# A change to a kernel

A Trainium2 kernel in Tile for eight cores. Each change is traced through the code before it is run; then its result is given, and at the end why.

## The inputs

From the reference program:

~~~python
D_MODEL = 1024
BATCH = 1
SEQ = 256
DEPTH = 2
N_HEADS = 16
HEAD_DIM = D_MODEL // N_HEADS
N_MIXERS = 2
DILATED_GROUPS = ((128, 1), (512, 4), (2048, 16))
N_DIL_GROUPS = len(DILATED_GROUPS)
N_KV_HEADS = 4
Q_PER_KV = N_HEADS // N_KV_HEADS
Q_BLOCK = 128
GRID_W = 64
ROPE_THETA = 10000.0
D_FF = (7 * D_MODEL) // 2
N_EXPERTS = 8
TOP_K = 2
N_MOD = 6
EPS = 1e-6
NEG_INF = -1e30
kernel_name = 'hybrid_dilated_axial_moe_encoder'
_drawn_inputs = setup_float32
def setup_float32(seed: int = 0) -> dict:
    key = jax.random.key(0)
    ks = jax.random.split(key, 18)
    f32 = jnp.float32
    D = D_MODEL
    def nrm(k, shape, fan_in):
        return jax.random.normal(k, shape, f32) * (fan_in ** -0.5)
    return {
        'x': jax.random.normal(ks[0], (BATCH, SEQ, D), f32),
        'c': jax.random.normal(ks[1], (BATCH, D), f32),
        'mod_w': nrm(ks[2], (DEPTH, D, N_MOD * D), D),
        'mod_b': 0.02 * jax.random.normal(ks[3], (DEPTH, N_MOD * D), f32),
        'norm_g': 1.0 + 0.02 * jax.random.normal(ks[4], (DEPTH, 4, D), f32),
        'l0_w_in': nrm(ks[5], (D, N_DIL_GROUPS * 3 * D), D),
        'l0_w_out': nrm(ks[6], (D, D), D),
        'l0_ffn_w_gate': nrm(ks[7], (D, D_FF), D),
        'l0_ffn_w_up': nrm(ks[8], (D, D_FF), D),
        'l0_ffn_w_down': nrm(ks[9], (D_FF, D), D_FF),
        'l1_w_in': nrm(ks[10], (D, D + 2 * N_KV_HEADS * HEAD_DIM), D),
        'l1_q_norm_g': 1.0 + 0.02 * jax.random.normal(ks[11], (HEAD_DIM,), f32),
        'l1_k_norm_g': 1.0 + 0.02 * jax.random.normal(ks[12], (HEAD_DIM,), f32),
        'l1_w_out': nrm(ks[13], (D, D), D),
        'l1_router_w': nrm(ks[14], (D, N_EXPERTS), D),
        'l1_exp_w_gate': nrm(ks[15], (N_EXPERTS, D, D_FF), D),
        'l1_exp_w_up': nrm(ks[16], (N_EXPERTS, D, D_FF), D),
        'l1_exp_w_down': nrm(ks[17], (N_EXPERTS, D_FF, D), D_FF),
    }
def setup_float32(seed=0):
    import zlib
    import numpy as np
    out = dict(_drawn_inputs(seed))
    spreads = {}
    factors = {'l1_q_norm_g': 3.654, 'l1_k_norm_g': 3.653}
    for name, (base, spread) in spreads.items():
        noise = np.random.default_rng([zlib.crc32(name.encode()), seed]).standard_normal(out[name].shape)
        drawn = base * np.exp(spread * noise) if base else spread * noise
        out[name] = __import__('jax').numpy.asarray(drawn.astype(out[name].dtype))
    for name, factor in factors.items():
        out[name] = (out[name] * factor).astype(out[name].dtype)
    return out
def setup_inputs():
    return {k: jnp.asarray(v).astype(jnp.bfloat16) for k, v in setup_float32(0).items()}
~~~

## The kernel

This version passes the check below. Parts that the changes do not touch are left out, as marked.

~~~python
import numpy as np
import concourse.bass as bass
from concourse import mybir
from concourse.dve_ops import TENSOR_MUL_SAT
F32, F16, BF = mybir.dt.float32, mybir.dt.float16, mybir.dt.bfloat16
AF = mybir.ActivationFunctionType
ALU = mybir.AluOpType
AX = mybir.AxisListType
RG = [list(range(8))]
D, T, DFF, FS = 1024, 256, 3584, 448
EPS = 1e-6
PERM = np.array([2 * (p % 128) + p // 128 for p in range(256)])
def input_shard_spec():
    ax = ("core_a", "core_b", "hbm")
    return {
        "l0_ffn_w_gate": (None, ax),
        "l0_ffn_w_up": (None, ax),
        "l0_ffn_w_down": (ax, None),
        "l1_exp_w_gate": (None, None, ax),
        "l1_exp_w_up": (None, None, ax),
        "l1_exp_w_down": (None, ax, None),
    }
def _tables():
# ... lines 24 to 27 left out
    for qt in range(2):
# ... lines 29 to 33 left out
        ):
            d = np.abs(q - k[None, :])
            ok = (d <= win) & (d % dil == 0)
            dist[qt, :, lo:lo + len(k)] = np.where(ok, d, 1e30)
    slopes = np.exp2(-8.0 * np.arange(1, 17) / 16).astype(np.float32)
    nsl = np.zeros((8, 128, 2), np.float32)
# ... lines 40 to 62 left out
def kernel(tc, ins, outs):
# ... lines 64 to 71 left out
    def act(**kw):
        i = nc.scalar.activation(**kw)
        if table["load"] is not None:
            tc.add_manual_dep(i.ins, table["load"].ins.name, order_dep, reason="table")
        table["last"] = i
        return i
    def use_table(name):
        i = nc.scalar.preload_act_table_set(name)
        if table["last"] is not None:
            tc.add_manual_dep(i.ins, table["last"].ins.name, order_dep, reason="table")
        table["load"] = i
    def after(i, j):
        tc.add_manual_dep(i.ins, j.ins.name, order_dep, reason="order")
        return i
    def gated(i, j):
        tc.add_manual_dep(i.ins, j.ins.name, sync_dep, reason="gate")
        return i
    wq, plan, depth = [], [], [4]
    def wdma(out, in_, gate=None):
        i = nc.sync.dma_start(out=out, in_=in_)
        if len(wq) >= depth[0]:
            tc.add_manual_dep(i.ins, wq[-depth[0]].ins.name, sync_dep, reason="pace")
        if gate is not None:
            tc.add_manual_dep(i.ins, gate.ins.name, sync_dep, reason="gate")
        wq.append(i)
        return i
    def emit(n, gate=None):
        while n and plan:
            n -= 1
            p = plan.pop(0)
            if callable(p):
                p = p()
                plan[0:0] = p[1:]
                p = p[0]
            wdma(*p, gate=gate)
# ... lines 107 to 114 left out
    ):
        def pa(shape, dt=F32):
            return psa.tile(shape, dt, name="pa", tag="pa")
        def pb(shape, dt=F32):
            return psb.tile(shape, dt, name="pb", tag="pb")
        def exchange(out, in_, pattern, gather):
            with tc.collective(replica_groups=RG, shared_outs=[out], sems=1) as cc:
                (recv,) = cc.sems
                kw = {"repeat": pattern} if gather else {"rearrange": pattern}
                inc = cc.remote_dma_broadcast_einops(out, in_, remote_sem=recv, **kw)
                cc.wait_inc(recv, inc, acquire=[out])
        use_table("natural_log_exp_and_others")
        rowsA = cst.tile([128, 128], BF, name="rowsA")
        rowsB = cst.tile([128, 128], BF, name="rowsB")
        ident = cst.tile([128, 128], F16, name="ident_s")
# ... lines 130 to 133 left out
        modw0 = wts.tile([128, 8, 256], BF, name="modw0", tag="w")
        wdma(modw0[:], ins["mod_w"][0].rearrange("(k p) n -> p k n", p=128)[:, :, bass.ds(pid * 256, 256)])
        early = wts.tile([128, 9216], BF, name="early", tag="w")
# ... lines 137 to 144 left out
        nsl = cst.tile([128, 2], F32, name="nsl_s")
        sel = cst.tile([128, 2, 32], BF, name="sel_s")
        win = wts.tile([128, 9, 8, 128], BF, name="win", tag="w")
        wv = ins["l0_w_in"].rearrange("(k p) n -> p k n", p=128)
        wdma(win[:, 0], wv[:, :, bass.ds(pid * 128, 128)])
        rem = cst.tile([128, 4, 1024], BF, name="rem")
        big = cst.tile([128, 6144], BF, name="big")
        onesb = cst.tile([128, 128], BF, name="onesb")
        nc.vector.memset(onesb[:], 1.0)
        blk1 = cst.tile([128, 128], BF, name="blk1")
        nc.vector.memset(blk1[:], 0.0)
        nc.vector.memset(blk1[0:64, 0:64], 1.0)
        nc.vector.memset(blk1[64:128, 64:128], 1.0)
        epst = cst.tile([128, 1], F32, name="epst")
        nc.vector.memset(epst[:], EPS)
        eps64 = cst.tile([128, 1], F32, name="eps64")
        nc.vector.memset(eps64[:], 64 * EPS)
        zero = cst.tile([128, 128], BF, name="zero")
        nc.gpsimd.memset(zero[:], 0.0)
        ones16 = cst.tile([128, 128], F16, name="ones16")
        nc.vector.memset(ones16[:], 1.0)
        identb = cst.tile([128, 128], BF, name="identb")
        nc.vector.tensor_copy(identb[:], ident[:])
        made = {}
        vA = cst.tile([128, 104], F32, name="vA")
        p = pa([128, 104])
        nc.tensor.matmul(p[:, 96:104], lhsT=rowsA[96:104, :], rhs=ident[96:104, 96:104], start=True, stop=True)
        cT = cst.tile([128, 8], F32, name="cT")
        nc.vector.tensor_copy(cT[:], p[:, 96:104])
        cact = cst.tile([128, 8], F16, name="cact")
        ex = wrk.tile([128, 8], F32, name="ex")
# ... lines 176 to 179 left out
        def modmm(w, nb, name):
            ps = pa([128, nb])
            for b in range(nb):
                for k in range(8):
                    made["mm"] = nc.tensor.matmul(ps[:, b:b + 1], lhsT=w[:, k, b * 128:(b + 1) * 128],
                                                  rhs=cact[:, k:k + 1], start=(k == 0), stop=(k == 7))
                    if "op" in made:
                        after(made["mm"], made["op"])
            loc = cst.tile([128, nb], F32, name=name + "l")
            made["m"] = nc.vector.tensor_copy(loc[:], ps[:])
            return loc[:]
        def modall(nb, name):
            return cst.tile([128, 8, nb], F32, name=name)
# ... lines 193 to 204 left out
        vB = cst.tile([128, 64], F32, name="vB")
# ... lines 206 to 209 left out
        cs = cst.tile([128, 2, 256], F16, name="cs_s")
        rot = cst.tile([128, 128], F16, name="rot_s")
        tri = cst.tile([128, 640], F16, name="tri_s")
        iota = tri[:, 128:640]
        rw = cst.tile([128, 8, 8], BF, name="rw")
        rowsC = cst.tile([2, 128], BF, name="rowsC")
        def addmb(src, nb, off, name):
            out = cst.tile([128, nb], F32, name=name)
            nc.vector.tensor_tensor(out=out[:], in0=src[:].rearrange("p r b -> p (r b)"), in1=vA[:, off:off + nb],
                                    op=ALU.add)
            return out
        def scale1(sc, g, name):
            out = cst.tile([128, 8], F32, name=name)
            made[name] = nc.vector.scalar_tensor_tensor(out=out[:], in0=sc, scalar=1.0, in1=g, op0=ALU.add, op1=ALU.mult)
            return out
        def prod(a, b, name):
            out = cst.tile([128, 8], F32, name=name)
            nc.vector.tensor_tensor(out=out[:], in0=a, in1=b, op=ALU.mult)
            return out
# ... lines 229 to 231 left out
        ps = pb([128, 512])
        for _ in range(6):
            after(nc.tensor.matmul(ps[:], lhsT=zero[:], rhs=modw0[:, 0:2].rearrange("p k n -> p (k n)"), start=True,
                                   stop=True), made["mm"])
        xT = cst.tile([128, 8, 32], F32, name="xT")
        diag = cst.tile([128, 2, 128], F16, name="diag")
        for q in range(2):
            junk = wrk.tile([128, 1024], BF, name="junk", tag="ms")
            ssq = wrk.tile([128, 1], F32, name="ssq")
            if q == 0:
                after(act(out=junk[:], in_=xb[:, q], func=AF.Square, accum_out=ssq[:]), made["ex"])
            else:
                after(nc.vector.tensor_tensor_reduce(out=junk[:], in0=xb[:, q], in1=xb[:, q], scale=1.0, scalar=0.0,
                                                     op0=ALU.mult, op1=ALU.add, accum_out=ssq[:]), made["m"])
            act(out=ssq[:], in_=ssq[:], func=AF.Ln, scale=1.0 / D, bias=epst[:])
# ... lines 247 to 268 left out
        tc.add_manual_dep(i.ins, made["A1"].ins.name, sync_dep, reason="after the first exchange")
        qk = cst.tile([128, 2, 3, 256], F16, name="qk")
# ... lines 271 to 280 left out
        W = {}
        def wo_rows(l):
            return ins[f"l{l}_w_out"][bass.ds(pid * 128, 128)]
        def plan_modw1():
            t = wts.tile([128, 5120], BF, name="modw1", tag="w")
            W["modw1"] = m = t[:, 0:4096].rearrange("p (k n) -> p k n", k=8)
            W["wo0"] = wo = t[:, 4096:5120]
            return [(m[:, 2 * j:2 * j + 2], mwv[0, :, 2 * j:2 * j + 2, bass.ds(pid * 512 + 2048, 512)])
                    for j in range(4)] + [(wo, wo_rows(0))]
        def plan_mid():
            t = wts.tile([128, 9216], BF, name="mid", tag="w")
            W["wo1"] = wo = t[:, 8192:9216]
            W["l1w"] = l1w = t[:, 0:2048].rearrange("p (k n) -> p k n", k=8)
            W["modw2"] = m = t[:, 2048:8192].rearrange("p (k n) -> p k n", k=8)
            l1v = ins["l1_w_in"].rearrange("(k p) n -> p k n", p=128)
            pid2 = nc.sync.snap(pid // 2)
            return [(m[:, 2 * j:2 * j + 2], mwv[1, :, 2 * j:2 * j + 2, bass.ds(pid * 768, 768)]) for j in range(4)] + [
                (l1w[:, :, 0:128], l1v[:, :, bass.ds(pid * 128, 128)]),
                (l1w[:, :, 128:192], l1v[:, :, bass.ds(pid2 * 64 + 1024, 64)]),
                (l1w[:, :, 192:256], l1v[:, :, bass.ds(pid2 * 64 + 1280, 64)]),
                (wo, wo_rows(1)),
            ]
        def plan_ffn(g, u, d, name, rems):
            def f():
                t = wts.tile([128, 10240], BF, name=name, tag="w")
# ... lines 306 to 310 left out
                    for k in range(0, 8, 2):
                        out.append((gu[:, k:k + 2, 448 * j:448 * j + 448],
                                    src.rearrange("(k p) f -> p k f", p=128)[:, k:k + 2]))
                for c in range(3):
                    out.append((dn[:, c], d[128 * c:128 * c + 128]))
                for dd, slot, half in rems:
                    out.append((rem[64 * half:64 * half + 64, slot], dd[384:448]))
                return out
            return f
        def plan_expert(e):
            dd = ins["l1_exp_w_down"]
            return plan_ffn(ins["l1_exp_w_gate"][e], ins["l1_exp_w_up"][e], dd[e], f"e{e}",
                            [(dd[e + i], e // 2, i) for i in range(2)] if e % 2 == 0 else [])
        def plan_moe():
            W["moe"] = wts.tile([128, 10240], BF, name="moe", tag="w")
            return plan_expert(5)()
        plan += [plan_modw1,
                 plan_ffn(ins["l0_ffn_w_gate"], ins["l0_ffn_w_up"], ins["l0_ffn_w_down"], "ffn0",
                          [(ins["l0_ffn_w_down"], 3, 0)]),
                 plan_mid] + [plan_expert(e) for e in range(5)] + [plan_moe, plan_expert(6), plan_expert(7)]
        emit(9)
        gated(nc.sync.dma_start(out=cs[:], in_=cs_d[:, :, :]), made["qk"])
        gated(nc.sync.dma_start(out=rot[:], in_=rot_d[:, :]), made["qk"])
        gated(nc.sync.dma_start(out=tri[:], in_=tri_d[:, :]), made["qk"])
        gated(nc.sync.dma_start(out=rw[:], in_=ins["l1_router_w"].rearrange("(k p) e -> p k e", p=128)), made["qk"])
        for j, nm in enumerate(("l1_q_norm_g", "l1_k_norm_g")):
            for hh in range(2):
                gated(nc.sync.dma_start(out=rowsC[j:j + 1, 64 * hh:64 * hh + 64],
                                        in_=ins[nm].rearrange("(o d) -> o d", o=1)), made["qk"])
        def expsum(src, neg, P, scale):
            den = wrk4.tile([128, 1], F32, name="den")
            act(out=P, in_=src, func=AF.Exp, scale=scale, bias=neg, accum_out=den[:])
            return den
        def pv(Ps, dens, O, vs):
            tps, pts = [], []
            for (q, h, hs, qs), P, den in zip(units, Ps, dens):
                n = len(vs(h, q))
                dg = wrk4.tile([128, 128], F16, name="dg")
                nc.vector.reciprocal(out=den[:], in_=den[:])
                made["dg"] = nc.vector.tensor_scalar(out=dg[:], in0=ident[:], scalar1=den[:], scalar2=None, op0=ALU.mult)
                tp = pa([128, n, 128])
                for i in range(n):
                    nc.tensor.matmul(tp[:, i], lhsT=P[:, i * 128:(i + 1) * 128], rhs=dg[:], start=True, stop=True)
                tps.append(tp)
                if len(tps) % 2:
                    continue
                for tp in tps[-2:]:
                    pt = wrk4.tile([128, n, 128], F16, name="pt")
                    if len(pts) % 2:
                        nc.scalar.copy(pt[:], tp[:])
                    else:
                        after(nc.vector.tensor_copy(pt[:], tp[:]), made["dg"])
                    pts.append(pt)
            for (q, h, hs, qs), pt in zip(units, pts):
                for i, v in enumerate(vs(h, q)):
                    made["pv"] = nc.tensor.matmul(O[hs, qs], lhsT=v, rhs=pt[:, i], start=(i == 0),
                                                  stop=(i == len(vs(h, q)) - 1), skip_group_check=True)
        units = [(q, h, slice(64 * h, 64 * h + 64), slice(128 * q, 128 * q + 128)) for q in range(2) for h in range(2)]
        Ss, Ps, dens = [], [], []
        for q, h, hs, qs in units:
            S = pa([128, 512])
            nc.tensor.matmul(S[:, 0:256], lhsT=qk[hs, 0, 0, qs], rhs=qk[hs, 1, 0, :], start=True, stop=True)
            for g in (1, 2):
                nc.tensor.matmul(S[:, 128 + 128 * g:256 + 128 * g], lhsT=qk[hs, 0, g, qs], rhs=qk[hs, 1, g, qs],
                                 start=True, stop=True)
            Ss.append(S)
        for (q, h, hs, qs), S in zip(units, Ss):
            ms = wrk.tile([128, 512], F32, name="ms", tag="ms")
            neg = wrk4.tile([128, 1], F32, name="neg")
            nc.vector.tensor_tensor_reduce(out=ms[:], in0=S[:], in1=bias[:, h, q], scale=-1.0, scalar=3.0e38,
                                           op0=ALU.add, op1=ALU.min, accum_out=neg[:])
            P = wrk4.tile([128, 512], F16, name="P")
            dens.append(expsum(ms[:], neg[:], P[:], -1.0))
            Ps.append(P)
        vt = cst.tile([128, 2, 3, 128], F16, name="vt")
# ... lines 386 to 393 left out
        O = pb([128, 256])
        hsl = lambda h: slice(64 * h, 64 * h + 64)
        pv(Ps, dens, O, lambda h, q: [vt[:, 0, 0, hsl(h)], vt[:, 1, 0, hsl(h)], vt[:, q, 1, hsl(h)], vt[:, q, 2, hsl(h)]])
        oT = cst.tile([128, 256], F16, name="oT0", tag="oT")
        made["oT"] = nc.vector.tensor_copy(oT[:], O[:])
        GG = [[None] * 2, [None] * 2]
        AA = [[None] * 2, [None] * 2]
        BB = [[None] * 2, [None] * 2]
        m2 = modall(4, "m2a")
        def mod0():
            mv = addmb(m2, 32, 16, "mv2")
            GG[0][0] = prod(mv[:, 0:8], ng(0, 1), "GG00")
            BB[0][1] = mv[:, 8:16]
            AA[0][1] = scale1(mv[:, 16:24], ng(0, 2), "AA01")
            GG[0][1] = prod(mv[:, 24:32], ng(0, 3), "GG01")
        def bck(v):
            return v.unsqueeze(2).broadcast_to([128, 8, 32])
        def bct(v):
            return v.unsqueeze(1).broadcast_to([128, 8, 32])
        def rstd(src, between=None):
            sq = wrk.tile([128, 8, 32], BF, name="sq")
            act(out=sq[:], in_=src, func=AF.Square)
            if between is not None:
                between()
            ss = pb([128, 32])
            for m in range(8):
                nc.tensor.matmul(ss[:], lhsT=onesb[:], rhs=sq[:, m], start=(m == 0), stop=(m == 7))
            rs = wrk.tile([128, 32], F32, name="rs")
            act(out=rs[:], in_=ss[:], func=AF.Ln, scale=1.0 / D, bias=epst[:])
            act(out=rs[:], in_=rs[:], func=AF.Exp, scale=-0.5)
            return rs
        def residual(yps, gg, out=None):
            t = wrk.tile([128, 8, 32], F32, name="rt", tag="rt")
            rs = rstd(yps, lambda: nc.vector.tensor_tensor(out=t[:], in0=yps, in1=bck(gg), op=ALU.mult))
            nc.vector.tensor_tensor(out=t[:], in0=t[:], in1=bct(rs[:]), op=ALU.mult)
            nc.vector.tensor_tensor(out=xT[:] if out is None else out, in0=xT[:], in1=t[:], op=ALU.add)
        def modulated(a, b, name):
            u = wrk.tile([128, 8, 32], F32, name="u", tag="u")
            nc.vector.tensor_tensor(out=u[:], in0=xT[:], in1=bck(a), op=ALU.mult)
            rs = rstd(xT[:])
            nc.vector.tensor_tensor(out=u[:], in0=u[:], in1=bct(rs[:]), op=ALU.mult)
            h = cst.tile([128, 8, 32], F16, name=name + "l")
            made["h"] = nc.vector.tensor_tensor(out=h[:], in0=u[:], in1=bck(b), op=ALU.add)
            return h
        Hv = big[:, 0:2048].bitcast(F16).rearrange("p (r k t) -> p r k t", r=8, k=8)
        def modulate_gather(a, b, name):
            h = modulated(a, b, name)
            exchange(Hv, h[:], "R p k t -> S p R k t", True)
            return Hv
        def reduce_scatter(make, halves=False, extra=None):
            yb = big[:, 2048:4096].bitcast(F16).rearrange("p (x s m t) -> p x s m t", x=2, s=8, m=4)
            yr = big[:, 4096:6144].bitcast(F16).rearrange("p (x r f) -> p x r f", x=2, r=8)
            with tc.collective(replica_groups=RG, shared_outs=[yr[:, 0], yr[:, 1]] + ([extra[0][:]] if extra else []),
                               sems=3) as cc:
                for x in range(2):
                    for i in range(2):
                        ps = make(2 * x + i)
                        for j in range(2):
                            src, dst = ps[:, j], yb[:, x, :, 2 * i + j, :]
                            if halves:
                                src = src.rearrange("p (h s t) -> p s h t", h=2, s=8)
                                dst = dst.rearrange("p s (h t) -> p s h t", h=2)
                            else:
                                src = src.rearrange("p (s t) -> p s t", s=8)
                            made["y"] = (nc.scalar.copy if j else nc.vector.tensor_copy)(dst, src)
                    inc = cc.remote_dma_broadcast_einops(yr[:, x], yb[:, x].rearrange("p s m t -> p s (m t)"),
                                                         remote_sem=cc.sems[x], rearrange="R p S f -> S p R f")
                if extra is not None:
                    cc.remote_dma_broadcast_einops(extra[0][:], extra[1](), remote_sem=cc.sems[2],
                                                   repeat="R p b -> S p R b")
                for x in range(2):
                    cc.wait_inc(cc.sems[x], inc, acquire=[yr[:, x]])
                if extra is not None:
                    cc.wait_inc(cc.sems[2], inc, acquire=[extra[0][:]])
            if extra is not None:
                extra[2]()
            y = pa([128, 8, 32])
            for x in range(2):
                for r in range(8):
                    nc.tensor.matmul(y[:, 4 * x:4 * x + 4].rearrange("p m t -> p (m t)"), lhsT=ident[:], rhs=yr[:, x, r],
                                     start=(r == 0), stop=(r == 7))
            return y
        def outproj(oT, wo, extra=None):
            def make(i):
                ps = pb([128, 2, 256])
                for j in range(2):
                    m = 2 * i + j
                    made["op"] = nc.tensor.matmul(ps[:, j], lhsT=wo[:, m * 128:(m + 1) * 128], rhs=oT[:], start=True,
                                                  stop=True)
                return ps
            return reduce_scatter(make, extra=extra)
        def warm(n):
            ps = pb([128, 512])
            for _ in range(n):
                nc.tensor.matmul(ps[:], lhsT=zero[:], rhs=iota.bitcast(BF), start=True, stop=True)
        y = outproj(oT, W["wo0"], (m2, lambda: modmm(W["modw1"], 4, "m2"), mod0))
        ps = pb([128, 8, 32])
        for k in range(8):
            for q in range(2):
                after(nc.tensor.matmul(ps[:, k], lhsT=xb[:, q, k * 128:(k + 1) * 128], rhs=sel[:, q],
                                       start=(q == 0), stop=(q == 1)), made["op"])
        nc.vector.tensor_copy(xT[:], ps[:])
        emit(8, made["y"])
        residual(y[:], GG[0][0][:])
        H = modulate_gather(AA[0][1][:], BB[0][1], "H0")
        emit(21, made["h"])
        warm(10)
        use_table("silu_and_others")
        def gate_up(gu, rhs, at, half, s, bank, pe=None, ac=None, ve=None, outer=False):
            pe = pe or (lambda a: a.rearrange("p (r t) -> p r t", r=8))
            ac = ac or (lambda a: a)
            ch = {}
            for i in range(4):
                b = bank(i)
                ch[2 * i], ch[2 * i + 1] = b[:, 0], b[:, 1]
            def chunks(*cs):
                for ks in ([(k, k + 1) for k in range(0, 8, 2)] if outer else [range(8)]):
                    for c in cs:
                        for k in ks:
                            nc.tensor.matmul(pe(ch[c]), lhsT=gu[:, k, c * 128:(c + 1) * 128], rhs=rhs(k),
                                             start=(k == 0 and (c % 2 == 0 or not outer)), stop=(k == 7),
                                             skip_group_check=outer)
            def silu(c):
                pn = 128 if c < 3 else 64
                act(out=ac(s[0:pn, c]), in_=ac(ch[c][0:pn]), func=AF.Silu)
            def mult(f0):
                c, lo = f0 // 128, f0 % 128
                u, ul = 3 + (f0 + 64) // 128, (f0 + 64) % 128
                ol = 64 * half if c == 3 else lo
                o, a, b = at[ol:ol + 64, c], s[lo:lo + 64, c], ch[u][ul:ul + 64]
                if ve is None:
                    nc.vector.tensor_tensor(out=o, in0=a, in1=b, op=ALU.mult)
                else:
                    nc.vector.custom_op(TENSOR_MUL_SAT, out=ve(o), in0=ve(a), in1=ve(b), s0=3.0e38, s1=-3.0e38)
# ... lines 528 to 547 left out
        vC = cst.tile([128, 2], F32, name="vC")
        p = pa([128, 2])
        nc.tensor.matmul(p[:], lhsT=rowsC[:, :], rhs=ident[0:2, 0:2], start=True, stop=True)
        nc.vector.tensor_copy(vC[:], p[:])
        cosg = cst.tile([128, 2, 256], F16, name="cosg")
        rotg = cst.tile([128, 2, 128], F16, name="rotg")
        for j in range(2):
            nc.gpsimd.tensor_scalar(out=cosg[:, j], in0=cs[:, 0], scalar1=vC[:, j:j + 1], scalar2=None, op0=ALU.mult)
            nc.gpsimd.tensor_scalar(out=rotg[:, j], in0=rot[:], scalar1=vC[:, j:j + 1], scalar2=None, op0=ALU.mult)
        sv = [cst.tile([128, 4, 256], BF, name="sv0")[:],
              qk[:].bitcast(BF).rearrange("p a g n -> p (a g n)")[:, 0:1024].rearrange("p (c n) -> p c n", c=4)]
        at = wrk.tile([128, 4, 256], BF, name="at", tag="ms")
        nc.gpsimd.memset(at[64:128, 3], 0.0)
        gu0, dn0 = W["ffn0"]
        gate_up(gu0, lambda k: H[:, :, k, :], at, 0, sv[0], lambda i: pa([128, 2, 256]))
        use_table("natural_log_exp_and_others")
        m3 = modall(6, "m3a")
        def mod1():
            mv = addmb(m3, 48, 48, "mv3")
            BB[1][0] = mv[:, 0:8]
            AA[1][0] = scale1(mv[:, 8:16], ng(1, 0), "AA10")
            GG[1][0] = prod(mv[:, 16:24], ng(1, 1), "GG10")
            BB[1][1] = mv[:, 24:32]
            AA[1][1] = scale1(mv[:, 32:40], ng(1, 2), "AA11")
            GG[1][1] = prod(mv[:, 40:48], ng(1, 3), "GG11")
        def ffn_down(i):
            ps = pb([128, 2, 256])
            for j in range(2):
                m = 2 * i + j
                for f in range(4):
                    w = dn0[:, f] if f < 3 else rem[:, 3]
                    nc.tensor.matmul(ps[:, j], lhsT=w[:, m * 128:(m + 1) * 128], rhs=at[:, f],
                                     start=(f == 0), stop=(f == 3))
            return ps
        y = reduce_scatter(ffn_down, extra=(m3, lambda: modmm(W["modw2"], 6, "m3"), mod1))
        emit(7, made["y"])
        residual(y[:], GG[0][1][:])
        H = modulate_gather(AA[1][0][:], BB[1][0], "H1")
        emit(20, made["h"])
        warm(9)
        qr = cst.tile([128, 256], F16, name="qr")
        k2 = cst.tile([128, 256], F16, name="k2")
        vT = cst.tile([128, 256], F16, name="vT")
        rsq = cst.tile([128, 2, 2], F32, name="rsq")
        for j in (1, 0):
            pn = 128 if j == 0 else 64
            ps = pa([128, 256])
            for k in range(8):
                nc.tensor.matmul(ps[:].rearrange("p (r t) -> p r t", r=8),
                                 lhsT=W["l1w"][:, k, 128 * j:128 * j + 128], rhs=H[:, :, k, :],
                                 start=(k == 0), stop=(k == 7))
            raw = wrk.tile([128, 256], F16, name="raw")
            nc.scalar.copy(raw[0:pn], ps[0:pn])
            sq = wrk.tile([128, 256], BF, name="sq1")
            act(out=sq[0:pn], in_=ps[0:pn], func=AF.Square)
            rq = pb([128, 256])
            nc.tensor.matmul(rq[0:pn], lhsT=rotg[0:pn, j, 0:pn], rhs=raw[0:pn], start=True, stop=True)
            if j:
                ss = pb([128, 256])
                nc.tensor.matmul(ss[0:pn], lhsT=blk1[0:pn, 0:pn], rhs=sq[0:pn], start=True, stop=True)
                rs = wrk.tile([128, 256], F32, name="rs1", tag="ms")
                act(out=rs[0:pn], in_=ss[0:pn], func=AF.Ln, scale=1.0 / 64, bias=epst[0:pn])
                act(out=rs[0:pn], in_=rs[0:pn], func=AF.Exp, scale=-0.5)
                nc.vector.tensor_copy(vT[64:128], ps[64:128])
            else:
                ss = pb([128, 2, 2])
                for q in range(2):
                    nc.tensor.matmul(ss[:, q], lhsT=sq[:, q * 128:(q + 1) * 128], rhs=blk1[:, 0:128:64], start=True,
                                     stop=True)
                act(out=rsq[:], in_=ss[:], func=AF.Ln, bias=eps64[:])
                act(out=rsq[:], in_=rsq[:], func=AF.Exp, scale=-0.5)
            t1 = wrk.tile([128, 256], F32, name="t1", tag="rt")
            nc.vector.tensor_tensor(out=t1[0:pn], in0=raw[0:pn], in1=cosg[0:pn, j], op=ALU.mult)
            t2 = wrk.tile([128, 256], F32, name="t2", tag="u")
            nc.vector.tensor_tensor(out=t2[0:pn], in0=rq[0:pn], in1=cs[0:pn, 1], op=ALU.mult)
            if j:
                nc.vector.tensor_tensor(out=t1[0:pn], in0=t1[0:pn], in1=t2[0:pn], op=ALU.add)
                nc.vector.tensor_tensor(out=k2[0:pn], in0=t1[0:pn], in1=rs[0:pn], op=ALU.mult)
                nc.scalar.copy(k2[64:128], k2[0:64])
            else:
                nc.vector.tensor_tensor(out=qr[:], in0=t1[:], in1=t2[:], op=ALU.add)
        Ss, Ps, dens, negs = [], [], [], []
        for q, h, hs, qs in units:
            S = pa([128, 256])
            nc.tensor.matmul(S[:], lhsT=qr[hs, qs], rhs=k2[hs, :], start=True, stop=True)
            Ss.append(S)
        for (q, h, hs, qs), S in zip(units, Ss):
            neg = wrk4.tile([128, 1], F32, name="neg")
            nc.vector.tensor_reduce(out=neg[:], in_=S[:], axis=AX.X, op=ALU.max, negate=True)
            nc.vector.tensor_tensor(out=neg[:], in0=neg[:], in1=rsq[:, q, h:h + 1], op=ALU.mult)
            P = wrk4.tile([128, 512], F16, name="P")
            dens.append(expsum(S[:], neg[:], P[:, 0:256], rsq[:, q, h:h + 1]))
            Ps.append(P)
        v1 = cst.tile([128, 2, 64], F16, name="v1")
        ps = pb([128, 2, 64], F16)
        for q in range(2):
            nc.tensor.transpose(ps[:, q], vT[64:128, q * 128:(q + 1) * 128], ident[64:128, 64:128])
        nc.scalar.copy(v1[:], ps[:])
        O = pb([128, 256])
        pv(Ps, dens, O, lambda h, q: [v1[:, 0], v1[:, 1]])
        oT = cst.tile([128, 256], F16, name="oT1", tag="oT")
        nc.vector.tensor_copy(oT[:], O[:])
        y = outproj(oT, W["wo1"])
        emit(10, made["y"])
        residual(y[:], GG[1][0][:])
        h2 = modulated(AA[1][1][:], BB[1][1], "H2")
        lg = pb([32, 8])
        for k in range(8):
            nc.tensor.matmul(lg[:], lhsT=h2[:, k], rhs=rw[:, k], start=(k == 0), stop=(k == 7))
        tr = pa([32, 1024], F16)
        for k in range(8):
            nc.tensor.transpose(tr[:, k * 128:(k + 1) * 128], h2[:, k], ident[:])
        pay = cst.tile([32, 32], F16, name="pay")
        top = wrk.tile([32, 8], F32, name="top")
        nc.vector.max(out=top[:], in_=lg[:])
        idx = wrk.tile([32, 8], mybir.dt.uint32, name="idx")
        nc.vector.max_index(out=idx[:], in_max=top[:], in_values=lg[:])
        neg = wrk.tile([32, 1], F32, name="neg2")
        nc.vector.tensor_scalar(out=neg[:], in0=top[:, 0:1], scalar1=-1.0, scalar2=None, op0=ALU.mult)
        el = wrk.tile([32, 8], F32, name="el")
        act(out=el[:], in_=lg[:], func=AF.Exp, bias=neg[:])
        own = cst.tile([32, 1024], BF, name="own", tag="rows")
        nc.scalar.copy(own[:, 0:512], tr[:, 0:512])
        g_ = nc.scalar.copy(own[:, 512:1024], tr[:, 512:1024])
        idf = wrk.tile([32, 2], F32, name="idf")
        nc.vector.tensor_scalar(out=idf[:], in0=idx[:, 0:2], scalar1=1.0, scalar2=None, op0=ALU.add)
        i8 = iota[0:32, 0:8]
        m1_ = wrk.tile([32, 8], F32, name="m1_")
        nc.vector.tensor_scalar(out=m1_[:], in0=i8, scalar1=idf[:, 0:1], scalar2=None, op0=ALU.is_equal)
        nc.vector.scalar_tensor_tensor(out=pay[:, 0:8], in0=i8, scalar=idf[:, 1:2], in1=m1_[:], op0=ALU.is_equal,
                                       op1=ALU.add)
        nc.vector.memset(pay[:, 8:9], 0.0)
        nc.vector.tensor_tensor_scan(out=pay[:, 9:17], data0=iota[0:32, 0:1].broadcast_to([32, 8]), data1=pay[:, 0:8],
                                     initial=0.0, op0=ALU.mult, op1=ALU.add)
        den = wrk.tile([32, 1], F32, name="den2")
        nc.vector.tensor_tensor_reduce(out=el[:], in0=el[:], in1=pay[:, 0:8], scale=1.0, scalar=0.0, op0=ALU.mult,
                                       op1=ALU.add, accum_out=den[:])
        nc.vector.reciprocal(out=den[:], in_=den[:])
        nc.vector.tensor_scalar(out=pay[:, 16:24], in0=el[:], scalar1=den[:], scalar2=None, op0=ALU.mult)
        depth[0] = 6
        emit(20, g_)
        mw = W["moe"]
        htok = mw[:, 0:2048].rearrange("p (h f) -> p h f", h=2)
        he = [mw[:, 2048 + 2048 * i:4096 + 2048 * i].rearrange("p (k n) -> p k n", k=8) for i in range(2)]
        av = [mw[:, 6144 + 1024 * i:7168 + 1024 * i].rearrange("p (c n) -> p c n", c=4) for i in range(2)]
        ohg = mw[:, 8192:9216].bitcast(F16).rearrange("p (h s) -> p h s", h=2)
        for i in range(2):
            nc.gpsimd.memset(av[i][64 - 64 * i:128 - 64 * i, 3], 0.0)
        route = cst.tile([128, 2, 24], F16, name="route")
        with tc.collective(replica_groups=RG, shared_outs=[htok, route[:]], sems=2) as cc:
            s0, s1 = cc.sems
            pat, sz = "R (h p) f -> S (R p) h f", {"h": 2, "p": 16}
            n1 = cc.remote_dma_broadcast_einops(route[:], pay[:, 0:24], remote_sem=s1, repeat=pat, sizes=sz)
            n0 = cc.remote_dma_broadcast_einops(htok, own[:], remote_sem=s0, repeat=pat, sizes=sz)
            cc.wait_inc(s1, n1, acquire=[route[:]])
            cc.wait_inc(s0, n0, acquire=[htok])
        use_table("silu_and_others")
        msk = route[:, :, 0:8]
        rp = pa([128, 4, 8])
        rank, cnt, off = rp[:, 0:2], rp[:, 2], rp[:, 3]
        nc.tensor.matmul(rp[:, 2:4].rearrange("p a e -> p (a e)"), lhsT=ones16[:], rhs=route[:, 0, 0:16], start=True,
                         stop=False)
        nc.tensor.matmul(rp[:, 2:4].rearrange("p a e -> p (a e)"), lhsT=ones16[:], rhs=route[:, 1, 0:16], start=False,
                         stop=True)
        nc.tensor.matmul(rank[:, 0], lhsT=tri[:, 0:128], rhs=route[:, 0, 0:8], start=True, stop=True)
        nc.tensor.matmul(rank[:, 1], lhsT=ones16[:], rhs=route[:, 0, 0:8], start=True, stop=False)
        nc.tensor.matmul(rank[:, 1], lhsT=tri[:, 0:128], rhs=route[:, 1, 0:8], start=False, stop=True)
        ints = cst.tile([1, 17], mybir.dt.int32, name="ints")
        nc.vector.tensor_scalar(out=ints[:, 16:17], in0=rp[0:1, 3, 7:8], scalar1=-256.0, scalar2=0.0, op0=ALU.add,
                                op1=ALU.max)
# ... lines 718 to 720 left out
        rm = cst.tile([128, 2, 8], F32, name="rm")
        nc.vector.tensor_tensor(out=rm[:], in0=rank, in1=msk, op=ALU.mult)
        def onehot(e):
            oh = wrk3.tile([128, 2, 256], BF, name="oh")
            for h in range(2):
                (nc.vector if e < 2 else nc.gpsimd).tensor_scalar(
                    out=oh[:, h], in0=iota[:, 0:256], scalar1=rm[:, h, e:e + 1], scalar2=None, op0=ALU.is_equal)
            return oh
        ohs = {0: onehot(0)}
        ET = mybir.EngineType
        engines = {ET.PE: nc.tensor, ET.DVE: nc.vector, ET.Activation: nc.scalar}
        why = "counts of 256 tokens and their sums"
        reg = {et: ({}, {}, {}) for et in engines}
        def load_counts(g):
            for et, eng in engines.items():
                _, v = nc.values_load_multi_w_load_instructions(
                    ints[0:1, 4 * g:4 * g + 4], engines={et}, min_val=1, max_val=256, skip_runtime_bounds_check_because=why)
                es = [4 * g + i for i in range(4)]
                r = [eng.shape_register(e) for e in es]
                eng.move_shape(r, [[(1, v[i])] for i in range(4)])
                reg[et][0].update(zip(es, r))
                if et != ET.PE:
                    r = [eng.shape_register(8 + e) for e in es]
                    eng.move_shape(r, [[(1, v[i]), (256, 2)] for i in range(4)])
                    reg[et][1].update(zip(es, r))
        def load_offsets(g):
            for et in (ET.DVE, ET.Activation):
                _, v = nc.values_load_multi_w_load_instructions(
                    ints[0:1, 8 + 4 * g:12 + 4 * g], engines={et}, min_val=0, max_val=512,
                    skip_runtime_bounds_check_because=why)
                reg[et][2].update({4 * g + i: v[i] for i in range(4)})
                if g == 1:
                    _, v = nc.values_load_multi_w_load_instructions(
                        ints[0:1, 16:17], engines={et}, min_val=0, max_val=256, skip_runtime_bounds_check_because=why)
                    reg[et][2][7] = v[0]
        load_counts(0)
        gate = route[:, :, 16:24]
        pos = wrk.tile([128, 2, 8], F32, name="pos")
        ofb = cst.tile([128, 8], F32, name="ofb")
        nc.vector.tensor_copy(ofb[:], off)
        nc.vector.tensor_tensor(out=pos[:], in0=rm[:], in1=ofb[:].unsqueeze(1).broadcast_to([128, 2, 8]), op=ALU.add)
        nc.vector.tensor_tensor(out=pos[:], in0=pos[:], in1=msk, op=ALU.mult)
        sab = cst.tile([128, 2, 2], F32, name="sab")
        gab = cst.tile([128, 2, 2], F32, name="gab")
# ... lines 765 to 767 left out
        sel8 = wrk.tile([128, 2, 8], F32, name="sel8")
        nc.vector.tensor_tensor(out=sel8[:], in0=pos[:], in1=sab[:, 0].unsqueeze(2).broadcast_to([128, 2, 8]),
                                op=ALU.is_equal)
        nc.vector.tensor_tensor(out=sel8[:], in0=sel8[:], in1=gate, op=ALU.mult)
# ... lines 772 to 774 left out
        def by(et, two=False):
            def f(e):
                return lambda a: a.shape_from_register(reg[et][1 if two else 0][e])
            return f
        PEn, ACn, VEn = by(ET.PE), by(ET.Activation), by(ET.DVE)
        AC2, VE2 = by(ET.Activation, True), by(ET.DVE, True)
        yp = [pb([128, 2, 256]) for _ in range(4)]
        gp = [pa([128, 2, 256]) for _ in range(4)]
        for ps in yp + gp[2:]:
            nc.tensor.matmul(ps[:].rearrange("p a n -> p (a n)"), lhsT=zero[:], rhs=tri[:, 128:640].bitcast(BF), start=True, stop=True)
        Yt = big[:].rearrange("p (m n) -> p m n", m=8)
        def gather(e):
            h = he[e % 2]
            for i in range(4):
                ps = gp[i]
                for j in range(2):
                    for q in range(2):
                        nc.tensor.matmul(PEn(e)(ps[:, j]), lhsT=htok[:, q, (2 * i + j) * 128:(2 * i + j + 1) * 128],
                                         rhs=PEn(e)(ohs[e][:, q]), start=(q == 0), stop=(q == 1))
                o = h[:, 2 * i:2 * i + 2]
                if i % 2:
                    act(out=AC2(e)(o), in_=AC2(e)(ps[:]), func=AF.Copy)
                else:
                    nc.vector.tensor_copy(VE2(e)(o), VE2(e)(ps[:]))
        def down(e, part=range(4), out=yp):
            dn = W[f"e{e}"][1]
            at = av[e % 2]
            for i in part:
                for j in range(2):
                    m = 2 * i + j
                    for f in range(4):
                        w = dn[:, f] if f < 3 else rem[:, e // 2]
                        nc.tensor.matmul(PEn(e)(out[i][:, j]), lhsT=w[:, m * 128:(m + 1) * 128], rhs=PEn(e)(at[:, f]),
                                         start=(f == 0), stop=(f == 3))
                et = ET.Activation if i % 2 else ET.DVE
                o = Yt[:, 2 * i:2 * i + 2] if e < 7 else Yt[:, 2 * i:2 * i + 2, 256:768]
                o = o[:, :, bass.ds(reg[et][2][e], 256)]
                (nc.scalar.copy if i % 2 else nc.vector.tensor_copy)(o, out[i][:])
        def spread(j, out):
            ps = out[:].rearrange("p a n -> p (a n)").bitcast(BF)
            for m in range(8):
                nc.tensor.transpose(ps[:, m * 128:(m + 1) * 128], Yt[:, m, j * 128:(j + 1) * 128], identb[:])
            nc.vector.tensor_copy(ysl[:, j, 0:512], ps[:, 0:512])
            nc.scalar.copy(ysl[:, j, 512:1024], ps[:, 512:1024])
        def combine(i, ts):
            for j in range(2):
                m = 2 * i + j
                for t in ts:
                    nc.tensor.matmul(yp[i][:, j], lhsT=ysl[:, t, m * 128:(m + 1) * 128], rhs=gt[:, t],
                                     start=(t == 0 and j == 0), stop=(t == 3), skip_group_check=True)
            return yp[i]
        gather(0)
        for e in range(8):
            if e in (2, 3):
                emit(64)
            if e < 7:
                ohs[e + 1] = onehot(e + 1)
            half = e % 2
            if e == 7:
                down(6)
                for j in range(4):
                    for h in range(2):
                        nc.tensor.matmul(gp[j // 2][:, j % 2, h * 128:(h + 1) * 128],
                                         lhsT=ohg[:, h, j * 128:(j + 1) * 128], rhs=ident[:], start=True, stop=True)
                    if j % 2:
                        (nc.scalar.copy if j == 3 else nc.vector.tensor_copy)(gt[:, j - 1:j + 1], gp[j // 2][:])
                for j in range(2):
                    spread(j, yp[j])
            gate_up(W[f"e{e}"][0], lambda k: PEn(e)(he[half][:, k]), av[half], half, sv[half], lambda i: gp[i][:], PEn(e),
                    ACn(e), VEn(e), outer=e == 7)
            if e == 0:
                load_offsets(0)
                load_counts(1)
            if e == 2:
                load_offsets(1)
            if 0 < e < 7:
                down(e - 1, (0, 1))
            if e < 7:
                gather(e + 1)
            if e == 2:
                for h in range(2):
                    nc.gpsimd.tensor_scalar(out=ohg[:, h], in0=iota, scalar1=sab[:, 0, h:h + 1],
                                            scalar2=gab[:, 0, h:h + 1], op0=ALU.is_equal, op1=ALU.mult)
                    t = wrk4.tile([128, 512], F16, name="P")
# ... lines 859 to 863 left out
            if e == 4:
                post = wts.tile([128, 10240], BF, name="post", tag="w")
                ysl = post[:, 0:4096].rearrange("p (j f) -> p j f", j=4)
                gt = post[:, 4096:5120].rearrange("p (j t) -> p j t", j=4)
        for i in range(2):
            combine(i, (0, 1))
# ... lines 870 to 876 left out
        xo = cst.tile([128, 8, 32], BF, name="xo")
        residual(y[:], GG[1][1][:], xo[:])
        rows = cst.tile([32, 1024], BF, name="rows", tag="rows")
        ov = outs[0][0].rearrange("(r t q) d -> q t r d", q=2, t=32)
        allx = [wts.tile([32, 8, 512], BF, name=f"allx{x}", tag="w") for x in range(2)]
# ... lines 882 to 897 left out
~~~

## The check

Each version is built for the chip and then run in the instruction-level simulator with its race detector on. The run must end, and the outputs must be finite and agree with the reference within bounds. A version can fail by a data race, a semaphore race, a deadlock, NaN or inf, wrong values, a read of memory that it has not written, or a refusal by the build. The simulator fills memory that was never written with NaN and refuses most reads of bytes that still belong to an earlier tile. Tile gives a tile its slot at its first write; tiles of one tag take their slots in the order in which the code first writes them, while other ready work may be reordered; a deadlock over slots is found when the kernel is built.

## Change 1, to the kernel above

~~~diff
--- before.py
+++ after.py
@@ -337,6 +337,11 @@
             for hh in range(2):
                 gated(nc.sync.dma_start(out=rowsC[j:j + 1, 64 * hh:64 * hh + 64],
                                         in_=ins[nm].rearrange("(o d) -> o d", o=1)), made["qk"])
+        def heat(ps, n, dep):
+            w = ps.shape[-1] // 128
+            for _ in range(n):
+                after(nc.tensor.matmul(ps.rearrange("p (a n) -> p a n", a=w), lhsT=zero[:],
+                                       rhs=onesb[:].unsqueeze(1).broadcast_to([128, w, 128]), start=True, stop=True), dep)
         def expsum(src, neg, P, scale):
             den = wrk4.tile([128, 1], F32, name="den")
             act(out=P, in_=src, func=AF.Exp, scale=scale, bias=neg, accum_out=den[:])
@@ -349,8 +354,10 @@
                 nc.vector.reciprocal(out=den[:], in_=den[:])
                 made["dg"] = nc.vector.tensor_scalar(out=dg[:], in0=ident[:], scalar1=den[:], scalar2=None, op0=ALU.mult)
                 tp = pa([128, n, 128])
+                if len(tps) in (1, 2, 3):
+                    heat(tp[:].rearrange("p a n -> p (a n)"), 1, made["tp"])
                 for i in range(n):
-                    nc.tensor.matmul(tp[:, i], lhsT=P[:, i * 128:(i + 1) * 128], rhs=dg[:], start=True, stop=True)
+                    made["tp"] = nc.tensor.matmul(tp[:, i], lhsT=P[:, i * 128:(i + 1) * 128], rhs=dg[:], start=True, stop=True)
                 tps.append(tp)
                 if len(tps) % 2:
                     continue
@@ -468,6 +475,7 @@
             if extra is not None:
                 extra[2]()
             y = pa([128, 8, 32])
+            heat(y[:].rearrange("p m t -> p (m t)"), 8, made["end"])
             for x in range(2):
                 for r in range(8):
                     nc.tensor.matmul(y[:, 4 * x:4 * x + 4].rearrange("p m t -> p (m t)"), lhsT=ident[:], rhs=yr[:, x, r],
@@ -476,10 +484,12 @@
         def outproj(oT, wo, extra=None):
             def make(i):
                 ps = pb([128, 2, 256])
+                if i == 0:
+                    heat(ps[:].rearrange("p a n -> p (a n)"), 2, made["pv"])
                 for j in range(2):
                     m = 2 * i + j
-                    made["op"] = nc.tensor.matmul(ps[:, j], lhsT=wo[:, m * 128:(m + 1) * 128], rhs=oT[:], start=True,
-                                                  stop=True)
+                    made["op"] = made["end"] = nc.tensor.matmul(ps[:, j], lhsT=wo[:, m * 128:(m + 1) * 128], rhs=oT[:],
+                                                                start=True, stop=True)
                 return ps
             return reduce_scatter(make, extra=extra)
         def warm(n):
@@ -493,7 +503,7 @@
                 after(nc.tensor.matmul(ps[:, k], lhsT=xb[:, q, k * 128:(k + 1) * 128], rhs=sel[:, q],
                                        start=(q == 0), stop=(q == 1)), made["op"])
         nc.vector.tensor_copy(xT[:], ps[:])
-        emit(8, made["y"])
+        emit(9, made["y"])
         residual(y[:], GG[0][0][:])
         H = modulate_gather(AA[0][1][:], BB[0][1], "H0")
         emit(21, made["h"])
@@ -576,8 +586,8 @@
                 m = 2 * i + j
                 for f in range(4):
                     w = dn0[:, f] if f < 3 else rem[:, 3]
-                    nc.tensor.matmul(ps[:, j], lhsT=w[:, m * 128:(m + 1) * 128], rhs=at[:, f],
-                                     start=(f == 0), stop=(f == 3))
+                    made["end"] = nc.tensor.matmul(ps[:, j], lhsT=w[:, m * 128:(m + 1) * 128], rhs=at[:, f],
+                                                   start=(f == 0), stop=(f == 3))
             return ps
         y = reduce_scatter(ffn_down, extra=(m3, lambda: modmm(W["modw2"], 6, "m3"), mod1))
         emit(7, made["y"])
@@ -601,7 +611,7 @@
             sq = wrk.tile([128, 256], BF, name="sq1")
             act(out=sq[0:pn], in_=ps[0:pn], func=AF.Square)
             rq = pb([128, 256])
-            nc.tensor.matmul(rq[0:pn], lhsT=rotg[0:pn, j, 0:pn], rhs=raw[0:pn], start=True, stop=True)
+            made["rq"] = nc.tensor.matmul(rq[0:pn], lhsT=rotg[0:pn, j, 0:pn], rhs=raw[0:pn], start=True, stop=True)
             if j:
                 ss = pb([128, 256])
                 nc.tensor.matmul(ss[0:pn], lhsT=blk1[0:pn, 0:pn], rhs=sq[0:pn], start=True, stop=True)
@@ -629,6 +639,8 @@
         Ss, Ps, dens, negs = [], [], [], []
         for q, h, hs, qs in units:
             S = pa([128, 256])
+            if q == 0 and h == 0:
+                heat(S[:], 4, made["rq"])
             nc.tensor.matmul(S[:], lhsT=qr[hs, qs], rhs=k2[hs, :], start=True, stop=True)
             Ss.append(S)
         for (q, h, hs, qs), S in zip(units, Ss):
@@ -648,7 +660,7 @@
         oT = cst.tile([128, 256], F16, name="oT1", tag="oT")
         nc.vector.tensor_copy(oT[:], O[:])
         y = outproj(oT, W["wo1"])
-        emit(10, made["y"])
+        emit(13, made["y"])
         residual(y[:], GG[1][0][:])
         h2 = modulated(AA[1][1][:], BB[1][1], "H2")
         lg = pb([32, 8])
@@ -685,7 +697,7 @@
         nc.vector.reciprocal(out=den[:], in_=den[:])
         nc.vector.tensor_scalar(out=pay[:, 16:24], in0=el[:], scalar1=den[:], scalar2=None, op0=ALU.mult)
         depth[0] = 6
-        emit(20, g_)
+        emit(16, g_)
         mw = W["moe"]
         htok = mw[:, 0:2048].rearrange("p (h f) -> p h f", h=2)
         he = [mw[:, 2048 + 2048 * i:4096 + 2048 * i].rearrange("p (k n) -> p k n", k=8) for i in range(2)]
@@ -820,7 +832,7 @@
             for j in range(2):
                 m = 2 * i + j
                 for t in ts:
-                    nc.tensor.matmul(yp[i][:, j], lhsT=ysl[:, t, m * 128:(m + 1) * 128], rhs=gt[:, t],
+                    made["end"] = nc.tensor.matmul(yp[i][:, j], lhsT=ysl[:, t, m * 128:(m + 1) * 128], rhs=gt[:, t],
                                      start=(t == 0 and j == 0), stop=(t == 3), skip_group_check=True)
             return yp[i]
         gather(0)
~~~

### Trace

1. The hunks, in order.
- New helper `heat(ps, n, dep)`: n PE matmuls of `zero` by a broadcast `onesb` into `ps`, each with an order edge after `dep`.
- `pv`: one heat into `tp` for `len(tps)` 1, 2, 3 (tag `pa`); `made["tp"]` is recorded.
- `reduce_scatter`: eight heats into `y` (tag `pa`) before the summing matmuls.
- `outproj.make`: two heats into the first `ps` (tag `pb`); `made["end"]` is recorded.
- `emit(8` becomes `emit(9`; `ffn_down` records `made["end"]`.
- `made["rq"]` is recorded; four heats go into the first layer-1 `S`.
- `emit(10` becomes `emit(13`; `emit(20, g_)` becomes `emit(16, g_)`; `combine` records `made["end"]`.

2. Operands of `heat`. Widths: layer-0 `tp` [128,4,128] flattens to 512, so w=4; layer-1 `tp` has n=2, 256, w=2; `y` [128,8,32] gives 256, w=2; `make`'s `ps` gives 512, w=4; `S` gives 256, w=2. The rhs is `onesb[:].unsqueeze(1).broadcast_to([128, w, 128])`, at most 512 moving columns; the output is at most 512 fp32, one bank. The Trainium skill's PSUM page sets one bank as the limit of a matmul output, and 2048 bytes fits it exactly. Both inputs are BF in SBUF, the output is F32 in PSUM, and K=128 on both sides. `zero` comes from `nc.gpsimd.memset(zero[:], 0.0)` and `onesb` from `nc.vector.memset(onesb[:], 1.0)`, both long before `pv`, so nothing is read unwritten and 0 times 1 is finite. The partition dimension is dim 0; the zero-step dimension is a free one. Legal.

3. Do the heats leave anything in the sums? Each has `start=True, stop=True`, so it overwrites with 0.0 and sets the written bits. In this kernel the next matmul into each region carries `start=True`.
- `tp`: every `tp[:, i]` matmul has `start=True, stop=True`. For i=0 the bank's bits are cleared and columns 0:128 overwritten; i=1 clears again, but `tp[:, 0]` is complete and its data stays. The last trip is the same.
- `y`: x=0, r=0 has `start=True` on columns 0:128, and r=1..7 add. x=1, r=0 clears the bits, but x=0's group has ended; r=7 closes x=1. All 256 columns are overwritten.
- `ps` in `make(0)`: j=0 and j=1 each have `start=True, stop=True`.
- `S`: one matmul of 256 columns with `start=True`.
So zeros cannot survive anywhere that is read, and no accumulation is open in these banks when a heat runs.

4. Could a heat run after the real matmul and erase it? Both write the same tile, so Tile tracks the write-after-write, and both are on PE, where the skill's TensorE page says matmuls start and complete in program order. The heat is created first in the code. Readers such as `nc.vector.tensor_copy(pt[:], tp[:])` come after the real matmuls and depend on them. Closed.

5. Is each `made[...]` key set before use?
- `made["tp"]`: the first trip has `len(tps)` 0, so no heat, and its loop sets the key. The second trip has length 1 and uses tp0's last matmul; the fourth has length 3. In layer 1 the first trip resets it before its use.
- `made["pv"]`: set at the end of both `pv` calls, before either `outproj`.
- `made["end"]`: in the first `reduce_scatter`, `make` has run four times before `y`. The FFN sets it in `ffn_down`. The last reduction's call is left out, but `combine` sets the key in the printed loop with `(0, 1)`.
- `made["rq"]`: the j order is (1, 0), so it is the j=0 matmul by the time of `S`.
Every edge points to an earlier PE instruction, so these edges make no cycle.

6. Does an earlier first write upset PSUM slots? `yp` and `gp` hold four tiles each at once, so with 8 banks in all each pool has four slots. In `pv`, four `S` tiles fill `pa`, absent other use in the left-out `vt` lines. tp1's heat then needs S1's slot, freed by S1's reader: the DVE min-reduce in layer 0, the exp in layer 1. Does that reader need tp1? No; P1 feeds tp1, so the real matmul already needed it. tp2 and tp3 go likewise, with S2 and S3.
For `y`, the heat may run while the collective still waits. `modmm`'s `pa` tile is first written earlier in code and its copy to `loc` needs no `y`. In the last reduction `y` replaces an old `gp` tile whose readers precede. For `make(0)`, an old `pb` tile must be released; even if it were `O`, the `oT` copy needs only `pv`. The first `S` follows two `pa` tiles of the j loop and replaces an older one. None of these waits turns back on itself.

7. The emit counts. `plan_modw1` has 5 entries, ffn0 8+3+1=12, mid 4+3+1=8, an even expert 8+3+2=13, an odd one 11; the 8 gate/up entries rest on partly left-out lines, and they match the old counts (9+8=17=5+12; 21=8+13).
- `emit(9)`: modw1 5, ffn0 4.
- Now `emit(9, y)`: ffn0 8, mid 1 (before: ffn0 8).
- `emit(21)`: mid 7, e0 13, e1 1 (before: mid 8, e0 13).
- `emit(7)`: e1 entries 2..8 (before 1..7).
- `emit(20)`: e1 3, e2 13, e3 4 (before 4, 13, 3).
- Now `emit(13)`: e3 7, e4 6 (before 8, 2).
- Now `emit(16, g_)`: e4 7, e5 9 (before 11, 9).
Both versions total 95, so from `mw = W["moe"]` on the plan is identical. `W["moe"]` is set when `plan_moe` is called inside `emit(16)`. `W["wo1"]`, `W["l1w"]` and `W["modw2"]` are set earlier than before, and all mid entries are issued before the FFN's `modmm`.

8. Tag `w` slots. Order of first writes: modw0, early, win, modw1, ffn0, mid, e0, e1, e2, e3, e4, moe: unchanged. How many slots is left out, but `moe` is 12th and its `htok` is needed before expert 0 is used, so e0, the 7th, must still be held: at least six slots (7 through 12). With six, mid needs no release; e0 takes modw0's, and e1, now started one emit earlier, takes that of win or early. The last printed candidate reader of early's data, the `xb` matmuls for `xT`, comes before `emit(9`. More slots only relax this. e4 already had two entries before the router; four more need no new slot.

9. The DMA queue. The first mid entry is gated on `made["y"]`, a copy in `outproj` already traced; e1's first on `made["h"]`. Pacing waits on `wq[-4]`, an older DMA. Do the e4 pieces moved earlier hit live bytes? Its `rem` writes go to slot 2, used by no earlier user; e6 writes slot 3, shared with ffn0, still under `emit(64)`. `pid2` is snapped once in `plan_mid` and its uses on the same queue merely come a little later.

10. Forecast. The riskiest access is the eight-fold heat into `y`, which claims a `pa` bank before the collective ends; `start=(r == 0)` on both halves wipes its zeros, and its only order edge points back to `made["end"]`. The moved DMAs keep tile order and totals. No fault is found; what remains is the left-out pool sizes and final reduction call.

Verdict before the run: it passes the check (chance of passing: 90 in 100).

### Result

The version passed the check.

## Why change 1 passed

A near version deadlocked:

~~~text
concourse.bass_interp.DeadlockException: Deadlock detected!
Tile moe_1309 (needed by I-1328, InstRemoteDMABroadcastHostgenTriggerAnt from kernel.py::709) is waiting for a slot of tag 'w' of pool 'wts' (bufs=7); all of that tag's slots are held by e0_681, e1_695, e2_984, e3_998, e4_1217, e5_1310, e6_1322.
If the tiles on a line above must be live at the same time, raise bufs= for their tag or give some of them another tag.
Core 0, ins I-1330, InstRemoteDMABroadcastHostgenTriggerAnt from kernel.py::712 deadlocked waiting for instruction I-1328, InstRemoteDMABroadcastHostgenTriggerAnt from kernel.py::709 to complete in instruction I-1330
[cut]
~~~

From that version to this one:

~~~diff
--- before.py
+++ after.py
@@ -698,5 +698,5 @@
         nc.vector.tensor_scalar(out=pay[:, 16:24], in0=el[:], scalar1=den[:], scalar2=None, op0=ALU.mult)
         depth[0] = 6
-        emit(20, g_)
+        emit(16, g_)
         mw = W["moe"]
         htok = mw[:, 0:2048].rearrange("p (h f) -> p h f", h=2)
~~~

The easiest place to break is the number of weight pieces issued before the MoE collective. The counts before it sum to 9+9+21+7+20+13 = 79, and `emit(16, g_)` makes 95, the same as the parent's 75+20. The plan up to expert 4 holds 5+12+8+13+11+13+11+13 = 86 pieces, so nine of e5's eleven are issued and e6 is untouched; the eight gate/up pieces per expert rest on partly left-out lines.

`plan_moe` only calls tile() for `moe`. Its first write in the code comes after the emit, in the `av` memsets and the collective into `htok`. With e0 to e5 holding six slots, `moe` takes the seventh.

The near version's `emit(20, g_)` makes 99, so two e6 pieces are written ahead of `moe`. The message shows exactly that: `bufs=7`, all held by e0 to e6, with `moe_1309` waiting. Slot e0 is freed only after expert 0's `gate_up`, whose tokens are gathered from `htok`, inside `moe`.

The deciding rule, that a tile gets its slot at its first write and tiles of one tag in code order, comes from the check's text. The message gives the slot number. The heats reach no result: every real group after them opens with `start=True`.

On a chip. No chip run of this version is shown, and a pass in the simulator leaves that open.

The trace in hindsight. Step 7 decided it: the total of 95 is right, so the position before `moe` is the parent's.

Step 8 is false in "e3, e4, moe: unchanged" and "`moe` is 12th": e5's nine pieces are written before `moe`, which is 13th. "at least six slots" follows from that; e0 to e5 and `moe` need seven, the message's `bufs=7`. The trace's "e0 takes modw0's" holds only for the six slots it assumes: with seven, e0 needs no release and e1 is the first that does.

Step 9's "Pacing waits on `wq[-4]`" fails after `depth[0] = 6`, where it is `wq[-6]`.

Step 10 ranks the heat into `y` as riskiest, while the margin was two pieces. The pass settles the left-out pool sizes and final reduction call for the simulator.

To carry over. When weight prefetch counts are moved between emit calls, sum them up to the first write of each tile that shares the tag, not up to its tile() call, and check that the tiles live together still fit bufs.
